# A change to a kernel

A Trainium2 kernel in raw Bass. Each change is traced through the code before it is run; then its result is given, and at the end why.

## The inputs

From the reference program:

~~~python
D_MODEL = 1024
BATCH = 1
SEQ = 256
DEPTH = 2
N_MIXERS = 4
RMS_EPS = 1e-6
D_FF = ((8 * D_MODEL // 3 + 255) // 256) * 256
DA_HEAD_DIM = 64
DA_HEADS = D_MODEL // (2 * DA_HEAD_DIM)
DA_QBLOCK = 128
RT_HEADS = 4
RT_KEY_DIM = D_MODEL // RT_HEADS
RT_VAL_DIM = 2 * RT_KEY_DIM
RT_CHUNK = 128
SG_WIDTH = 3 * D_MODEL
SG_GROUPS = 8
SG_CHUNK = 128
LRU_WIDTH = ((4 * D_MODEL // 3 + 255) // 256) * 256
LRU_BLOCK = 128
LRU_BLOCKS = LRU_WIDTH // LRU_BLOCK
CONV_WIDTH = 4
RG_C = 8.0
DEPTH_2 = 1
CHUNK = 64
N_PAST_CHUNKS = 8
BAND = (N_PAST_CHUNKS + 1) * CHUNK
ATT_HEADS = 8
ATT_HEAD_DIM = 64
ATT_WIDTH = ATT_HEADS * ATT_HEAD_DIM
MAX_REL = 256
N_REL = 2 * MAX_REL + 1
DN_HEADS = 4
DN_HEAD_DIM = 128
DN_WIDTH = DN_HEADS * DN_HEAD_DIM
CONV_K = 4
D_FF_2 = 4 * D_MODEL
EPS = 1e-6
SPLITS = [ATT_WIDTH, 2 * ATT_WIDTH, 3 * ATT_WIDTH,
          3 * ATT_WIDTH + 3 * DN_WIDTH,
          3 * ATT_WIDTH + 4 * DN_WIDTH,
          3 * ATT_WIDTH + 4 * DN_WIDTH + DN_HEADS]
def setup_inputs(seed=0):
    out = dict(first_inputs(seed))
    for name, value in second_inputs(seed + 1).items():
        if name != "x":
            out[name + "_2"] = value
    return out
def setup_inputs(seed=0):
    import zlib
    import numpy as np
    out = dict(_drawn_inputs(seed))
    spreads = {}
    factors = {'ffn1_norm': 2.981,
     'ffn2_norm': 4.856,
     'da_q_gain': 2.907,
     'da_k_gain': 2.851,
     'da_subln': 3.195,
     'rt_subln': 32.218,
     'att_q_gain_2': 3.797,
     'att_k_gain_2': 3.771,
     'att_out_gain_2': 21.867,
     'dn_out_gain_2': 32.512,
     'rel_bias_2': 7.787,
     'dn_a_log_2': 5.125,
     'ffn_norm_gain_2': 8.0}
    for name, (base, spread) in spreads.items():
        noise = np.random.default_rng([zlib.crc32(name.encode()), seed]).standard_normal(out[name].shape)
        drawn = base * np.exp(spread * noise) if base else spread * noise
        out[name] = __import__('jax').numpy.asarray(drawn.astype(out[name].dtype))
    for name, factor in factors.items():
        out[name] = (out[name] * factor).astype(out[name].dtype)
    return out
~~~

## The kernel

This version passes the check below. Parts that the changes do not touch are left out, as marked.

~~~python
from contextlib import ExitStack
import numpy as np
import concourse.bass as bass
from concourse import mybir
ALU = mybir.AluOpType
ACT = mybir.ActivationFunctionType
AX_X = mybir.AxisListType.X
F32 = mybir.dt.float32
F32R = mybir.dt.float32r
P = 128
T = 256
D = 1024
KD = D // P
EPS = 1e-6
RING = 3
BLOCK = 2048
FF = 2816
FFC = FF // 256
# ... lines 19 to 22 left out
CHUNK = 64
# ... lines 24 to 26 left out
LEVELS = 6
# ... lines 28 to 33 left out
C_LEVEL = C_OWN_CUM + CHUNK
C_END = C_LEVEL + LEVELS * CHUNK
def constants():
# ... lines 37 to 45 left out
    for n in range(LEVELS):
# ... lines 47 to 60 left out
def first_then_second_block(nc, A, out):
    ctx = ExitStack()
    with ctx:
        def sb(name, shape, dt=F32):
            return ctx.enter_context(nc.sbuf_tensor(name, shape, dt))
        def sem(name):
            return ctx.enter_context(nc.semaphore(name))
# ... lines 68 to 75 left out
        with nc.sbuf_tensor("relu", [P, 2, 512], F32) as relu:
# ... lines 77 to 159 left out
        def by_pair(ap):
            return ap.rearrange("p (u n) -> p u n", u=8)
        def flat(ap):
            return ap.rearrange("p a b -> p (a b)")
        dn_tok = [by_pair(room[:, s * 1024:s * 1024 + 1024]) for s in range(3)]
        dn_kbe, dn_ktail, dn_vbeta = dn_tok
        dn_AT = by_pair(room[:, free:free + 512])
        dn_attT = by_pair(room[:, 5120:6144])
        dn_X = by_pair(room[:, free + 2048:free + 2560])
        dn_XT = by_pair(flat(conv_v)[:, 0:512])
        dn_LT = by_pair(xg[:, 0, 0:512])
        dn_exprow = by_pair(xg[:, 1, :])
        dn_Y = by_pair(room[:, free + 512:free + 1024])
        halves = [slice(0, CHUNK), slice(CHUNK, P)]
        first_half, second_half = halves
        dn_cross_LT = by_pair(xg[first_half, 0, 512:1024])
        dn_cross_AT = by_pair(flat(conv_v)[first_half, 512:1024])
        dn_XT_whole = by_pair(flat(dn_khT))
        dn_val = room[:, free:free + 512]
        dn_kcT = room[:, free + 2560:free + 3072].rearrange("p (h n) -> p h n", h=4)
        dn_N0 = by_pair(room[:, free + 2560:free + 3072])
# ... lines 181 to 183 left out
        sq8 = by_pair(square)
        dn_MT = [by_pair(square[:, 0:512]), by_pair(square[:, 512:1024])]
        att_y = mx_att[:, 0, :, :]
# ... lines 187 to 206 left out
        bank = [ctx.enter_context(nc.psum_tensor(f"bank{i}", [P, 512], F32)) for i in range(8)]
# ... lines 208 to 270 left out
        mx_tail_lo = sem("mx_tail_lo")
        mx_tail = sem("mx_tail")
        mx_ab = sem("mx_ab")
        mx_abs = sem("mx_abs")
        mx_exp = sem("mx_exp")
        mx_onep = sem("mx_onep")
        mx_ln = sem("mx_ln")
        mx_beta = sem("mx_beta")
        mx_g = sem("mx_g")
        mx_cum = sem("mx_cum")
        mx_dec = sem("mx_dec")
        mx_last = sem("mx_last")
        mx_last_diff = sem("mx_last_diff")
        mx_etail = sem("mx_etail")
        mx_rows = sem("mx_rows")
        mx_diff = sem("mx_diff")
        mx_exprow = sem("mx_exprow")
        mx_masked = sem("mx_masked")
        mx_convw_psum = sem("mx_convw_psum")
        mx_convw = sem("mx_convw")
        mx_conv_in = sem("mx_conv_in")
        mx_zero = sem("mx_zero")
        mx_conv = sem("mx_conv")
        mx_silu = sem("mx_silu")
        mx_tok_psum = sem("mx_tok_psum")
        mx_tok = sem("mx_tok")
        mx_dnsq = sem("mx_dnsq")
        mx_dnss = sem("mx_dnss")
        mx_dnr = sem("mx_dnr")
        mx_dnn = sem("mx_dnn")
        mx_ktail = sem("mx_ktail")
        mx_back_psum = sem("mx_back_psum")
# ... lines 303 to 309 stand in the diff
        mx_Y = sem("mx_Y")
# ... lines 311 to 317 stand in the diff
        mx_cross_LT = sem("mx_cross_LT")
        mx_cross_AT = sem("mx_cross_AT")
        mx_cross_X = sem("mx_cross_X")
        mx_qd = sem("mx_qd")
        mx_KS = sem("mx_KS")
        mx_vnew = sem("mx_vnew")
        mx_O = sem("mx_O")
        mx_SU = sem("mx_SU")
        mx_state = sem("mx_state")
        mx_osq = sem("mx_osq")
        mx_oss = sem("mx_oss")
        mx_or = sem("mx_or")
        mx_gate_gain = sem("mx_gate_gain")
        mx_y = sem("mx_y")
        mx_aT_psum = sem("mx_aT_psum")
        mx_aq = sem("mx_aq")
        mx_ak = sem("mx_ak")
        mx_S = sem("mx_S")
        mx_max = sem("mx_max")
        mx_P = sem("mx_P")
        mx_PT_psum = sem("mx_PT_psum")
        mx_PT = sem("mx_PT")
        mx_AV = sem("mx_AV")
        mx_ao = sem("mx_ao")
        mx_vbeta = sem("mx_vbeta")
        mx_tap = sem("mx_tap")
        mx_aoss = sem("mx_aoss")
        mx_aor = sem("mx_aor")
        mx_ay = sem("mx_ay")
        mx_tail_sb = sem("mx_tail_sb")
        rt_small = sem("rt_small")
        rt_decayed = sem("rt_decayed")
# ... lines 350 to 358 left out
        first = {}
        total = 0
        PHASES = [("ffn0", FFN_BLOCKS), ("da_in", 12), ("da_out", 4), ("ffn1", FFN_BLOCKS),
                  ("ffn2", FFN_BLOCKS), ("rt_in", 24), ("rt_out", 8), ("ffn3", FFN_BLOCKS),
                  ("mix_in", 14), ("mix_out", 4), ("ff2", 4 * FF2C)]
        for name, blocks in PHASES:
            first[name] = total
            total += blocks
        ffn_weights = [(A["ffn1_w_in"][0], A["ffn1_w_out"][0]), (A["ffn2_w_in"][0], A["ffn2_w_out"][0]),
                       (A["ffn1_w_in"][1], A["ffn1_w_out"][1]), (A["ffn2_w_in"][1], A["ffn2_w_out"][1])]
        GAIN_ROW = {0: 0, 3: 8, 1: 16, 4: 24, 2: 32, 5: 40, 6: 48, 7: 56}
        NORM_OF = {"ffn0": 0, "da_in": 1, "ffn1": 2, "ffn2": 3, "rt_in": 4, "ffn3": 5, "mix_in": 6, "ff2": 7}
        SCALES = {0: 1, 2: 2, 3: 3, 5: 5, 7: 6}
        RT_TURNED = 3 * FFC
        MX_TURNED = 4 * FFC + 4
        WHOLE = [0, FFC, 2 * FFC, 3 * FFC + 4, MX_TURNED + 3]
        def piece(tensor, q):
            return tensor[:, q % 2, (q // 2) * 512:(q // 2) * 512 + 512]
        def gain_of(g, k):
            return gain_cols[:, GAIN_ROW[g] + k:GAIN_ROW[g] + k + 1]
        def turned_x(k):
            return bank[4 + k // 4 * 2 + k % 2][:, k % 4 // 2 * T:k % 4 // 2 * T + T]
        def by_four(ap):
            return ap.rearrange("p (k n) -> p k n", k=4)
        last_out = [first[a] + b - 1 for a, b in PHASES
                    if a not in ("da_in", "rt_in", "mix_in")]
        level = [table[:, C_LEVEL + n * CHUNK:C_LEVEL + n * CHUNK + CHUNK].unsqueeze(1).to_broadcast([P, 8, CHUNK])
                 for n in range(LEVELS)]
        cum = table[:, C_CUM:C_CUM + P]
        last_row = table[:, C_LAST:C_LAST + P]
        sum_mask = table[:, C_OWN_CUM:C_OWN_CUM + CHUNK].unsqueeze(1).to_broadcast([P, 8, CHUNK])
        own_idents = table[:, C_OWN_IDENT:C_OWN_IDENT + CHUNK].unsqueeze(1).to_broadcast([P, 8, CHUNK])
# ... lines 391 to 397 stand in the diff
            eng.wait_ge(wt_used, RING + n + 1 + RING * turns)
        block = ctx.enter_context(nc.Block())
        @block.sync
        def _(sp):
            def claim(n, turns):
                sp.wait_ge(lo_ready, n + 1 + RING * turns)
            def load_in_pair(n, w, j, c, turns=0):
                claim(n, turns)
                rows = w.rearrange("(j k p) n -> j p k n", k=4, p=P)[j]
                dst = raw[:, n % RING, :].rearrange("p (k h n) -> p k h n", k=4, h=2)
                for h in range(2):
                    sp.dma_start(dst[:, :, h, :], rows[:, :, bass.ds(c * 256 + h * FF, 256)])\
                        .then_inc(raw_full[n % RING], 16)
            def load_in(n, w, j, col, turns=0):
                claim(n, turns)
                rows = w.rearrange("(j k p) n -> j p k n", k=4, p=P)[j]
                dst = raw[:, n % RING, :].rearrange("p (k n) -> p k n", k=4)
                for h in range(2):
                    sp.dma_start(dst[:, 2 * h:2 * h + 2, :], rows[:, 2 * h:2 * h + 2, bass.ds(col, 512)])\
                        .then_inc(raw_full[n % RING], 16)
            def load_out(n, w, r, turns=0):
                claim(n, turns)
                for h in range(2):
                    sp.dma_start(raw[:, n % RING, h * D:(h + 1) * D], w[bass.ds(r * 256 + h * P, P), :])\
                        .then_inc(raw_full[n % RING], 16)
            def load_first_half(kh):
                rows = ffn_weights[0][0].rearrange("(j k p) n -> j p k n", k=4, p=P)[0]
                dst = raw[:, 0, :].rearrange("p (k h n) -> p k h n", k=4, h=2)
                ks = slice(2 * kh, 2 * kh + 2)
                for h in range(2):
                    sp.dma_start(dst[:, ks, h, :], rows[:, ks, h * FF:h * FF + 256])\
                        .then_inc(raw_full[0] if kh else raw_half, 16)
# ... lines 430 to 438 left out
            def project(n0, w, chunks):
                with sp.Fori(0, chunks // 3) as i:
                    for u in range(6):
                        load_in(n0 + u, w, u % 2, i * 1536 + u // 2 * 512, turns=2 * i)
                for u in range(chunks // 3 * 6, chunks * 2):
# ... lines 444 to 470 left out
            def load_mix():
                w = A["w_in_2"][0].rearrange("(k p) n -> p k n", p=P)
                sp.dma_start(tail_w[:, :, :], w[:, :, 3584:3592]).then_inc(mx_small, 16)
                for dst, src in ((a_log, A["dn_a_log_2"][0]), (dt_bias, A["dn_dt_bias_2"][0])):
                    sp.dma_start(dst[:, :], src.partition_broadcast(P)).then_inc(mx_small, 16)
# ... lines 476 to 502 left out
        def _(act):
# ... lines 504 to 544 left out
            def cross_terms(b, at, ready, dst):
                act.wait_ge(in_done, ready)
                act.activation(dst, bank[at + b][:, T:2 * T], ACT.Copy).then_inc(cross_ready, 1)
            def ffn(f, n0):
                cb = FFC * f
                def silu(c, i=0, at=4):
                    for b in range(4):
# ... lines 552 to 559 left out
                        else:
                            dst = (relu, relu, hid)[b][:, 0, b % 2 * T:b % 2 * T + T]
                            cross_terms(b, at, 3 * (WHOLE[f] + c) + b + 1 + 3 * i, dst)
                def turn(c, i=0, at=0):
# ... lines 564 to 566 left out
                    act.activation(flat(hT_hi[:, at:at + 2, :]), hid[:, 0, :], ACT.Copy).then_inc(ht_hi_ready, 1)
# ... lines 568 to 581 left out
                last = FFC - 2
                turn(0, last)
                split(n0 + 4, turns=last)
                split(n0 + 5, turns=last)
                silu(1, last)
                turn(FFC - 1, at=2)
                split(n0 + 6, turns=last)
                split(n0 + FFN_BLOCKS + 1)
            def ff2(n0):
                def take(c, n_j1, i=0, turns=0, at=4):
                    for b in range(4):
                        dst = relu[:, b // 2, b % 2 * T:b % 2 * T + T]
                        if c and b == 0:
                            act.wait_ge(ht_lo_ready, 44 + 2 * c + 2 * i)
                        if b < 3:
                            cross_terms(b, at, 3 * (WHOLE[4] + c) + b + 1 + 3 * i, dst)
                        else:
                            used(act, n_j1, turns)
                            act.activation(dst, bank[at + 3][:, T:2 * T], ACT.Copy).then_inc(cross_ready, 1)
                def turn(c, n, b, i=0, turns=0):
                    act.wait_ge(hid_ready, 88 + 4 * c + 2 * b + 2 + 4 * i)
                    used(act, n + b, turns)
                    act.activation(flat(hT_hi[:, 2 * b:2 * b + 2, :]), relu[:, b, :], ACT.Copy).then_inc(ht_hi_ready, 1)
# ... lines 605 to 620 left out
            def read_chunk(n0, m0, m, dst, func=ACT.Copy, pair=None):
                for t in range(2):
# ... lines 623 to 629 left out
                    act.activation(dst[:, t, :], src[:, :], func, scale=rstd[:, t:t + 1])\
# ... lines 631 to 724 left out
            def rt():
                n0, n1 = first["rt_in"], first["rt_out"]
                def turned_y(h):
                    dst, _, at = rt_yT[h]
                    for t in range(2):
                        act.wait_ge(yT_psum, 2 * h + t + 1)
                        act.activation(dst[:, at:at + 4, t * P:t * P + P], by_four(bank[(6 if h else 0) + t][:, :]),
# ... lines 732 to 776 left out
            def mix():
# ... lines 778 to 784 left out
                def silu(s):
                    act.wait_ge(mx_conv, 12 * s + 12)
                    act.activation(flat(conv_out[s]), flat(conv_out[s]), ACT.Silu).then_inc(mx_silu, 1)
                def tokens(s):
                    for t in range(2):
                        act.wait_ge(mx_tok_psum, 2 * s + t + 1)
                        act.activation(flat(quarter(dn_tok[s], t)), bank[6 + t][:, :], ACT.Copy)\
                            .then_inc(mx_tok, 1)
                def squares(s):
# ... lines 794 to 796 left out
                    act.activation(flat(sq8), flat(dn_tok[s]), ACT.Square).then_inc(mx_dnsq, 1)
# ... lines 798 to 824 left out
                dst = [mx_att[:, m, :, :] for m in range(3)] + [mx_gate]
                def read(m):
                    read_chunk(n0, 11, m, dst[m - 3], ACT.Silu if m == 6 else ACT.Copy, mx_pair[m])
# ... lines 828 to 886 left out
                act.activation(flat(quarter(dn_exprow, 1)), bank[5][:, :], ACT.Exp).then_inc(mx_exprow, 1)
                act.activation(flat(dn_LT), flat(dn_LT), ACT.Exp).then_inc(mx_exprow, 1)
                for u in range(8):
                    at = u % 4 * P + CHUNK
                    last = act.activation(dn_cross_LT[:, u, :], bank[4 + u // 4][first_half, at:at + CHUNK], ACT.Exp,
                                          bias=neg_dec[first_half, u:u + 1])
                last.then_inc(mx_cross_LT, 1)
# ... lines 894 to 902 left out
                for c in range(2):
                    act.wait_ge(mx_aT_psum, 2 * c + 1)
                    act.activation(flat(qT[:, 2 * c:2 * c + 2, :]), bank[2 - 2 * c][:, :], ACT.Copy, scale=att_gain[:, 0:1])\
# ... lines 906 to 913 left out
                for n in range(1, LEVELS):
                    act.wait_ge(mx_Y, n)
                    act.activation(flat(dn_Y), bank[4][:, :], ACT.Copy).then_inc(mx_Ysb, 1)
                    probabilities(n)
                    if n + 1 == LEVELS:
                        probabilities(6)
                    turned_probabilities(n)
                    if n + 1 == LEVELS:
                        probabilities(7)
                turned_probabilities(6)
                act.wait_ge(mx_Z, 2 * LEVELS - 1)
                act.activation(dn_XT_whole[first_half, :, second_half], by_pair(bank[5][first_half, :]), ACT.Copy,
# ... lines 926 to 929 left out
                for t in range(2):
                    act.activation(relu[:, 0, :], att_y[:, t, :], ACT.Square, accum_out=head_ss[:, t:t + 1])\
                        .then_inc(mx_aoss, 1)
                    act.wait_ge(mx_aoss, t + 1)
                act.wait_ge(mx_val, 2)
# ... lines 935 to 973 left out
        def _(pool):
# ... lines 975 to 979 left out
            def norm(g):
# ... lines 981 to 986 left out
                elif g == 4:
# ... lines 988 to 990 left out
                elif g == 7:
                    pool.wait_ge(rstd_ready, g + 1)
                    pool.tensor_tensor(out_scale[:, :], rstd[:, :], rstd[:, :], ALU.mult).then_inc(scale_ready, 1)
            def da():
# ... lines 995 to 1000 left out
                for part, (h, heads) in enumerate(((0, 5), (5, 2), (7, 1))):
                    pool.tensor_copy(da_bias[part][:, :, 0:P], bias[:, h:h + heads, P:T])
                    last = pool.tensor_copy(da_bias[part][:, :, P:384], bias[:, h:h + heads, :])
                last.then_inc(bias_full, 1)
# ... lines 1005 to 1051 left out
            def mix():
# ... lines 1053 to 1082 left out
                pool.tensor_tensor(quarter(dn_kbe, 1), quarter(dn_tok[1], 1), wide(bed[:, 4:8]), ALU.mult)\
                    .then_inc(mx_ktail, 1)
                pool.tensor_tensor(quarter(dn_ktail, 0), quarter(dn_tok[1], 0), wide(etail[:, 0:4]), ALU.mult)\
# ... lines 1086 to 1090 left out
                pool.memset(dn_XT_whole[second_half, :, first_half], 0.0).then_inc(mx_zero, 1)
                pool.wait_ge(mx_zero, 3)
                pool.tensor_tensor(dn_qhT[:, :, P:T], dn_qhT[:, :, P:T], quarter(dn_exprow, 1), ALU.mult)\
# ... lines 1094 to 1116 left out
        def _(dve):
# ... lines 1118 to 1130 left out
            def ff2(n0):
# ... lines 1132 to 1139 left out
                def turn(c, b, i=0):
                    dve.wait_ge(ht_hi_ready, 44 + 2 * c + b + 1 + 2 * i)
                    dve.tensor_tensor(flat(hT_lo[:, 2 * b:2 * b + 2, :]), relu[:, b, :],
                                      flat(hT_hi[:, 2 * b:2 * b + 2, :]).bitcast(F32), ALU.subtract)\
# ... lines 1144 to 1161 left out
            def biased_maximum(dst, scores, bias, low):
                return dve.tensor_tensor_reduce(dst, scores, bias, -1.0, 3.0e38, ALU.add, ALU.min, low)
# ... lines 1164 to 1207 left out
            def whole(dst, at, b, cross, count):
                dve.wait_ge(cross_ready, count)
                dve.tensor_tensor(dst, bank[at + b][:, 0:T], cross, ALU.add).then_inc(in_taken, 1)
            def ffn(f, n0):
# ... lines 1212 to 1230 left out
                def turn(c, i=0, at=0):
                    dve.wait_ge(ht_hi_ready, cb + c + 1 + i)
                    dve.tensor_tensor(flat(hT_lo[:, at:at + 2, :]), hid[:, 0, :],
                                      flat(hT_hi[:, at:at + 2, :]).bitcast(F32), ALU.subtract).then_inc(ht_lo_ready, 1)
# ... lines 1235 to 1243 left out
                last = FFC - 2
                turn(0, last)
                split(n0 + 4, turns=last)
                split(n0 + 5, turns=last)
                hidden(1, last)
                turn(FFC - 1, at=2)
                split(n0 + 6, turns=last)
            def da():
# ... lines 1252 to 1270 left out
                def mix_maps(h):
# ... lines 1272 to 1276 left out
                    for b in range(2):
                        cols = slice(0, P) if b == 0 else slice(P, 384)
                        last = dve.tensor_scalar(prob1[:, cols], prob[:, h % 2, 1, cols], recip_lam[:, b:b + 1],
                                                 None, ALU.mult)
                        if b:
                            link(last)
# ... lines 1283 to 1369 left out
            def rt():
# ... lines 1371 to 1386 left out
                for m in range(12):
# ... lines 1388 to 1407 left out
                    elif m < 8:
# ... lines 1409 to 1424 left out
            def mix():
# ... lines 1426 to 1451 left out
                def convolve(s, taps=range(1, CONV_K)):
                    if 1 in taps:
                        dve.wait_ge(mx_conv_in, s + 1)
                    for j in taps:
                        for k in range(4):
# ... lines 1457 to 1461 left out
                            dst = conv_out[s][:, k, :]
                            dve.scalar_tensor_tensor(dst, conv_in[:, c, j:j + T], conv_w[:, 12 * j + c:12 * j + c + 1],
                                                     dst, ALU.mult, ALU.add).then_inc(mx_conv, 1)
# ... lines 1465 to 1478 left out
                def split_part(n, h):
# ... lines 1480 to 1482 left out
                    part = dve.tensor_tensor(w_lo[:, n % RING, at], raw[:, n % RING, at], w_hi[:, n % RING, at].bitcast(F32),
# ... lines 1484 to 1486 left out
                def level_mask(n):
                    if n > 2:
                        dve.wait_ge(mx_Y, n - 2)
                    dve.tensor_tensor(dn_MT[n % 2], dn_AT, level[n], ALU.mult).then_inc(mx_MT, 1)
# ... lines 1491 to 1498 left out
                def att_out(g):
# ... lines 1500 to 1502 left out
                    for t in range(2):
                        dve.tensor_tensor(att_y[:, t, g * 256:g * 256 + 256].rearrange("p (g d) -> p g d", d=AT_DH),
# ... lines 1505 to 1542 left out
                dve.wait_ge(mx_rows, 1)
                for b in range(2):
                    for r in halves:
                        last = dve.tensor_tensor(quarter(dn_LT, b)[r], by_four(bank[4 + b][:, :])[r, :, r],
                                                 dec[r, 4 * b:4 * b + 4].unsqueeze(2).to_broadcast([CHUNK, 4, CHUNK]),
                                                 ALU.subtract)
                link(last)
                dve.tensor_scalar(flat(dn_LT), flat(dn_LT), 0.0, None, ALU.min).then_inc(mx_diff, 1)
                split(n0 + 12)
                split(n0 + 13)
                dve.wait_ge(mx_etail, 2)
                link(dve.tensor_tensor(bed, beta, edec, ALU.mult))
                att_sum_squares(2)
                att_sum_squares(3)
                dve.wait_ge(table_full, 32)
                dve.wait_ge(mx_exprow, 2)
                link(dve.tensor_tensor(dn_LT, dn_LT, sum_mask, ALU.mult))
                dve.wait_ge(mx_rows, 2)
                dve.wait_ge(mx_conv, 36)
                dve.tensor_tensor(flat(dn_AT), flat(dn_LT), bank[4][:, :], ALU.mult).then_inc(mx_masked, 1)
                sum_squares(0)
                att_normalise(0)
                att_normalise(1)
                for t in range(2):
                    dve.wait_ge(mx_tok_psum, 4 + t + 1)
                    dve.tensor_tensor(quarter(dn_vbeta, t), by_four(bank[6 + t][:, :]), wide(beta[:, 4 * t:4 * t + 4]), ALU.mult)\
                        .then_inc(mx_vbeta, 1)
                sum_squares(1)
                for s in range(2):
                    dve.wait_ge(mx_dnr, s + 1)
                    dve.wait_ge(mx_tok, 4)
                    dve.tensor_tensor(dn_tok[s], dn_tok[s], wide(dn_rstd[:, s, :]), ALU.mult).then_inc(mx_dnn, 1)
                for c in range(2):
# ... lines 1576 to 1587 stand in the diff
                maxima(1)
                dve.wait_ge(mx_gram, 2)
                for r in halves:
                    own = dve.tensor_tensor(dn_attT[r, :, r], dn_LT[r], by_pair(bank[7][r, :]), ALU.mult)
# ... lines 1592 to 1598 stand in the diff
                    if n == 4:
                        att_out(0)
                    elif n in (2, 3):
                        split_part(n1, n - 2)
# ... lines 1603 to 1614 stand in the diff
                            dve.wait_ge(mx_cross_LT, 1)
                            dve.tensor_tensor(dn_cross_AT, dn_cross_LT, by_pair(bank[7][first_half, :]), ALU.mult)\
                                .then_inc(mx_cross_AT, 1)
                        maxima(n + 1)
                    else:
                        maxima(6)
# ... lines 1621 to 1632 stand in the diff
                dve.wait_ge(mx_Y, LEVELS)
                dve.tensor_tensor(dn_Y[second_half], by_pair(bank[4][second_half, :]),
                                  beta[second_half, :].unsqueeze(2).to_broadcast([CHUNK, 8, CHUNK]), ALU.mult)\
                    .then_inc(mx_inv, 1)
                dve.wait_ge(mx_gram, 4)
                dve.tensor_tensor(dn_attT[first_half, :, second_half], dn_cross_LT, by_pair(bank[7][first_half, :]), ALU.mult)\
                    .then_inc(mx_attT, 1)
                split(n1 + 1)
                att_out(1)
                dve.wait_ge(mx_val, 1)
                dve.tensor_copy(dn_vnew[0], bank[4][:, :]).then_inc(mx_vnew, 1)
                dve.wait_ge(mx_val, 3)
                dve.tensor_copy(flat(dn_kcT), bank[6][:, :]).then_inc(mx_kc, 1)
                dve.wait_ge(mx_SU, 1)
                dve.tensor_copy(dn_state, bank[7][:, :]).then_inc(mx_state, 1)
                dve.wait_ge(mx_aor, 1)
                dve.wait_ge(mx_ao, 4)
                for t in range(2):
                    dve.scalar_tensor_tensor(att_y[:, t, :], att_y[:, t, :], head_rstd[:, t:t + 1], out_gain[:, :],
                                             ALU.mult, ALU.mult).then_inc(mx_ay, 1)
                dve.wait_ge(mx_KS, 1)
                dve.wait_ge(mx_valsb, 1)
                dve.tensor_tensor(dn_vnew[1], dn_val, bank[6][:, :], ALU.subtract).then_inc(mx_vnew, 1)
                def turned_output(p, b):
                    for t in range(2):
                        dve.wait_ge(yT_hi, 8 + 2 * p + t + 1)
                        at = (slice(None), slice(4 * p, 4 * p + 4), slice(t * P, t * P + P))
                        dve.tensor_tensor(xT_lo[at], by_four(bank[b + t][:, :]), xT_hi[at].bitcast(F32), ALU.subtract)\
                            .then_inc(yT_lo, 1)
                turned_output(0, 0)
                for t in range(2):
                    dve.wait_ge(mx_osq, t + 1)
# ... lines 1665 to 1694 left out
        def _(pe):
            def split_product(dst, lT_hi, lT_lo, r_hi, r_lo, start, stop):
                pe.matmul(dst, lT_hi, r_hi, start=start, stop=False)
                pe.matmul(dst, lT_hi, r_lo, start=False, stop=False)
                return pe.matmul(dst, lT_lo, r_hi, start=False, stop=stop)
# ... lines 1700 to 1727 left out
            def out_block(n, lhs, k0, start, stop, turns=0, norm=None, accs=range(4)):
# ... lines 1729 to 1731 left out
                for q in accs:
# ... lines 1733 to 1741 left out
                    elif q == 3:
                        mm.then_inc(wt_used, 1)
            def whole_block(n, j, at, turns=0, norm=None, free=None, row=None):
# ... lines 1745 to 1747 left out
                def uppers(b):
                    for k in range(4):
# ... lines 1750 to 1754 left out
                        else:
                            mm = pe.matmul(bank[at + b][:, :], hi[:, k, b * P:b * P + P], flat(xT[:, 4 * j + k, :, :]),
# ... lines 1757 to 1781 left out
                elif j == 0:
# ... lines 1783 to 1807 left out
            def first_block():
                hi, lo = by_four(w_hi[:, 0, :]), by_four(w_lo[:, 0, :])
                pe.wait_ge(gain_ready, 1)
                for kh in range(2):
# ... lines 1812 to 1817 left out
                    for b in range(4):
                        for k in (2 * kh, 2 * kh + 1):
                            pe.matmul(bank[b][:, :], hi[:, k, b * P:b * P + P], flat(xT[:, k, :, :]), start=k == 0,
# ... lines 1821 to 1864 left out
            def da():
                n0 = first["da_in"]
                def out_part(h, q):
# ... lines 1868 to 1871 left out
                    elif h == 0 and q == 2:
# ... lines 1873 to 1880 left out
                    elif h == DA_H - 1:
                        mm.then_inc(acc_done, 1)
                def half_block(u, t):
                    n, m, j = n0 + u, u // 2, u % 2
                    if t == 0:
# ... lines 1886 to 1889 left out
                        elif j == 0:
# ... lines 1891 to 1898 left out
                    elif j == 1:
# ... lines 1900 to 2004 left out
            def rt():
# ... lines 2006 to 2019 left out
                for m in range(4, 12):
# ... lines 2021 to 2027 left out
                    for j in range(2):
# ... lines 2029 to 2041 left out
                        elif h >= 0:
                            pe.wait_ge(rt_att_lo_ready, h + 1)
                            if h:
                                pe.wait_ge(rt_y, 2 * h)
                            hi, lo = rt_att_hi[:, h % 2, :], rt_att_lo[:, h % 2, :]
                            for b, t, cols, start, stop in ((4, 0, slice(0, P), True, True), (5, 0, slice(P, T), True, False),
                                                            (5, 1, slice(T, 384), False, True)):
                                mm = split_product(bank[b][:, :], hi[:, cols], lo[:, cols], rt_v_hi[h][:, t, :],
                                                   rt_v_lo[h][:, t, :], start, stop)
                            mm.then_inc(o_psum, 1)
                turn_y(1)
                pe.wait_ge(proj_read, 6 + 2 * 14)
                for h in range(RT_H):
                    pe.wait_ge(yT_lo, 2 * h + 2)
                    for r in range(2):
                        out_block(n1 + 2 * h + r, rt_yT[h], rt_yT[h][2] + 2 * r, h == 0 and r == 0, h == 3 and r == 1,
                                  norm=5 if h == 3 and r == 1 else None)
                    if h < 2:
                        turn_y(h + 2)
            def mix():
                n0, n1 = first["mix_in"], first["mix_out"]
                def tail():
                    pe.wait_ge(mx_tail_lo, 1)
                    for k in range(KD):
                        mm = split_product(bank[6][0:8, 0:T], tail_hi[:, k, :], tail_lo[:, k, :], xT_hi[:, k, :],
                                           xT_lo[:, k, :], k == 0, k == KD - 1)
                    mm.then_inc(mx_tail, 1)
                def rows(src, b):
                    for u in range(8):
                        mm = pe.matmul(bank[b + u // 4][:, u % 4 * P:u % 4 * P + P],
                                       src[:, u:u + 1].to_broadcast([P, P]), ident, start=True, stop=True)
                    mm.then_inc(mx_rows, 1)
                def own_rows(src, b):
                    for u in range(8):
                        for r in halves:
# ... lines 2077 to 2084 stand in the diff
                    return mm
                def to_tokens(s):
                    pe.wait_ge(mx_silu, s + 1)
                    for t in range(2):
                        for h in range(4):
                            tr = pe.transpose(bank[6 + t][:, h * P:h * P + P],
                                              conv_out[s][:, h, t * P:t * P + P], ident)
                        tr.then_inc(mx_tok_psum, 1)
                def turn_att(c):
                    for s in range(2):
                        for k in range(2):
                            for t in range(2):
                                at = (2 * c + k) * P
                                tr = pe.transpose(bank[2 - 2 * c + s][:, k * T + t * P:k * T + t * P + P],
                                                  mx_att[:, s, t, at:at + P], ident)
                        tr.then_inc(mx_aT_psum, 1)
                def pair_scores(p):
                    if p:
                        pe.wait_ge(mx_max, 4 * p)
                    rows = [slice(m * AT_DH, (m + 1) * AT_DH) for m in range(2)]
                    for m in range(2):
                        pe.matmul(bank[m][:, 0:P], qT[rows[m], p, 0:P], kT[rows[m], p, 0:P], start=True, stop=False)
                    for m in range(2):
                        pe.matmul(bank[m][:, P:384], qT[rows[m], p, P:T], kT[rows[m], p, :], start=False, stop=True)\
                            .then_inc(mx_S, 1)
                def values(h):
                    pe.wait_ge(mx_P, 2 * h + 2)
                    if h:
                        pe.wait_ge(mx_PT, h)
                    for b in range(3):
                        tr = pe.transpose(bank[2][:, b * P:b * P + P], prob_a[h % 3][:, b * P:b * P + P], ident)
                    tr.then_inc(mx_PT_psum, 1)
                def values_2(h):
                    pe.wait_ge(mx_PT, h + 1)
                    if h == 4:
                        pe.wait_ge(mx_ao, 2)
                    v = mx_att[:, 2, :, h * AT_DH:h * AT_DH + AT_DH]
                    o = [bank[3][:, h % 4 * P + t * AT_DH:h % 4 * P + (t + 1) * AT_DH] for t in range(2)]
                    pe.matmul(o[0], probT[:, 0:P], v[:, 0, :], start=True, stop=True)
                    pe.matmul(o[1], probT[:, P:T], v[:, 0, :], start=True, stop=False)
                    pe.matmul(o[1], probT[:, T:384], v[:, 1, :], start=False, stop=True).then_inc(mx_AV, 1)
# ... lines 2126 to 2131 left out
                def by_head(dst, lhsT, rhs, start=True, stop=True):
                    for h in range(4):
                        at = slice(h * P, h * P + P)
                        mm = pe.matmul(dst[:, at], lhsT[:, h, :], rhs[:, at], start=start and (stop or h == 0),
                                       stop=stop and (start or h == 3))
                    return mm
                def turn_output(p, src, b):
                    for t in range(2):
                        for k in range(4):
                            tr = pe.transpose(bank[b + t][:, k * P:k * P + P], src[:, t, k * P:k * P + P], ident)
                        tr.then_inc(yT_psum, 1)
                for m in range(3):
                    if m == 1:
                        pe.wait_ge(row_ready, 5)
                    elif m == 2:
# ... lines 2147 to 2154 left out
                for m in range(3, 7):
                    for j in range(2):
# ... lines 2157 to 2159 left out
                        elif m == 3:
# ... lines 2161 to 2164 left out
                        elif m == 4 and j == 0:
                            pe.wait_ge(in_taken, 4 * (MX_TURNED + 3))
                        elif m == 4:
# ... lines 2168 to 2170 left out
                        elif m == 5 and j == 0:
# ... lines 2172 to 2175 left out
                        elif m == 5:
                            pe.wait_ge(mx_last_diff, 1)
                            to_tokens(0)
                        elif m == 6 and j == 0:
                            pe.wait_ge(mx_exprow, 1)
                            pe.wait_ge(mx_cross_LT, 1)
                            own_rows(beta, 4)
                            pe.wait_ge(mx_tok, 2)
                            to_tokens(1)
                            pe.wait_ge(proj_read, 6 + 2 * (11 + 5))
                        elif m == 6:
                            pe.wait_ge(mx_tok, 4)
                            to_tokens(2)
                        in_block(n0 + 2 * m + j, j, mx_pair[m] * 2, done=proj_done)
                pe.wait_ge(qk_normed, 12)
                pe.wait_ge(mx_masked, 1)
                pe.wait_ge(proj_read, 6 + 2 * (11 + 6))
                turn_att(0)
                pe.wait_ge(proj_read, 6 + 2 * 18)
                turn_att(1)
                pe.wait_ge(mx_tok, 4)
                pe.wait_ge(mx_vbeta, 2)
                for s in range(2):
                    pe.wait_ge(mx_dnn, s + 1)
                    for t in range(2):
                        for h in range(4):
                            tr = pe.transpose(bank[4 + s * 2 + t][:, h * P:h * P + P], dn_tok[s][:, 4 * t + h, :], ident)
                        tr.then_inc(mx_back_psum, 1)
                pe.wait_ge(mx_aq, 2)
                pe.wait_ge(mx_ak, 2)
                pair_scores(0)
                pe.wait_ge(mx_back, 4)
                for b, rhs in ((4, dn_khT), (7, dn_qhT)):
                    for u in range(8):
                        for r in halves:
                            tok = slice(u // 4 * P + r.start, u // 4 * P + r.stop)
# ... lines 2212 to 2218 stand in the diff
                                       start=True, stop=True)
                mm.then_inc(mx_N0T, 1)
# ... lines 2221 to 2231 stand in the diff
                    if n == 1:
                        pe.wait_ge(mx_attT, 1)
                        cross_gram(dn_khT)
                    elif n == 2:
                        pe.wait_ge(mx_cross_AT, 1)
# ... lines 2237 to 2245 stand in the diff
                        for at, r in (halves, halves[::-1]):
                            if n + 1 < LEVELS or r == first_half:
                                mm = pe.matmul(Z_of(u // 4)[r, u, :], dn_XT[at, u, :], dn_Y[at, u, :],
                                               start=True, stop=True)
# ... lines 2250 to 2274 stand in the diff
                                   start=True, stop=True)
                mm.then_inc(mx_val, 1)
                pe.wait_ge(mx_attT, 2)
                pe.wait_ge(mx_vnew, 1)
                by_head(bank[7], quarter(dn_ktail, 0), dn_vnew[0]).then_inc(mx_SU, 1)
                by_head(bank[4], quarter(dn_attT, 0), dn_vnew[0]).then_inc(mx_O, 1)
# ... lines 2281 to 2291 stand in the diff
                out_block(n1, (xT_hi, xT_lo), 0, True, False)
                out_block(n1 + 1, (xT_hi, xT_lo), 2, False, False, accs=(0,))
                pe.wait_ge(mx_y, 4)
                turn_output(1, dn_y, 6)
                out_block(n1 + 1, (xT_hi, xT_lo), 2, False, False, accs=(1, 2, 3))
                pe.wait_ge(yT_lo, 8 + 4)
                out_block(n1 + 2, (xT_hi, xT_lo), 4, False, False)
                out_block(n1 + 3, (xT_hi, xT_lo), 6, False, True, norm=7)
            pe.sem_inc(wt_used, RING)
            def keep_busy(count):
                for _ in range(count):
                    pe.matmul(bank[0][0:64, 0:64], neghalf[:, :], neghalf[:, :], start=True, stop=True)
            pe.wait_ge(pool_chain, 1)
            keep_busy(14)
            pe.wait_ge(table_full, 16)
            turn_gains(0)
            turn(0, 0)
            keep_busy(8)
            turn(0, 1)
            keep_busy(3)
            ffn(0, first["ffn0"])
            da()
            ffn(1, first["ffn1"])
            ffn(2, first["ffn2"])
            rt()
            ffn(3, first["ffn3"])
            mix()
            ff2(first["ff2"])
USED = ["x", "ffn1_norm", "ffn1_w_in", "ffn1_w_out", "mix_norm", "ffn2_norm", "ffn2_w_in", "ffn2_w_out",
        "da_w_in", "da_q_gain", "da_k_gain", "da_lambda", "da_subln", "da_w_out", "rt_w_in", "rt_subln",
        "rt_w_out", "mix_norm_gain_2", "w_in_2", "att_q_gain_2", "att_k_gain_2", "rel_bias_2",
        "att_out_gain_2", "dn_conv_w_2", "dn_a_log_2", "dn_dt_bias_2", "dn_out_gain_2", "w_out_2",
# ... lines 2324 to 2338 left out
~~~

## The check

Each version is built for the chip and then run in the instruction-level simulator with its race detector on. The run must end, and the outputs must be finite and agree with the reference within bounds. A version can fail by a data race, a semaphore race, a deadlock, NaN or inf, wrong values, a read of memory that it has not written, or a refusal by the build. The simulator fills memory that was never written with NaN and refuses most reads of bytes that still belong to an earlier tile.

## Change 1, to the kernel above

~~~diff
--- before.py
+++ after.py
@@ -303,7 +303,6 @@
         mx_back = sem("mx_back")
         mx_gram = sem("mx_gram")
         mx_attT = sem("mx_attT")
-        mx_N0 = sem("mx_N0")
         mx_N0T = sem("mx_N0T")
         mx_inv0 = sem("mx_inv0")
         mx_MT = sem("mx_MT")
@@ -311,7 +310,6 @@
         mx_Ysb = sem("mx_Ysb")
         mx_Z = sem("mx_Z")
         mx_inv = sem("mx_inv")
-        mx_XT0 = sem("mx_XT0")
         mx_val = sem("mx_val")
         mx_valsb = sem("mx_valsb")
         mx_kc = sem("mx_kc")
@@ -391,7 +389,7 @@
         def quarter(ap, b):
             return ap[:, 4 * b:4 * b + 4, :]
         def Z_of(b):
-            return by_pair(bank[5 - b][:, :])
+            return by_pair(bank[4 + b][:, :])
         def wide(ap):
             return ap.unsqueeze(2).to_broadcast([P, ap.shape[1], P])
         def used(eng, n, turns=0):
@@ -1576,12 +1574,14 @@
                     dve.wait_ge(mx_aT_psum, 2 * c + 2)
                     dve.tensor_scalar(flat(kT[:, 2 * c:2 * c + 2, :]), bank[3 - 2 * c][:, :], att_gain[:, 1:2], None,
                                       ALU.mult).then_inc(mx_ak, 1)
+                dve.wait_ge(mx_masked, 1)
+                dve.tensor_tensor(dn_N0, dn_AT, level[0], ALU.mult).then_inc(mx_inv0, 1)
                 dve.wait_ge(mx_bias, 17)
                 maxima(0)
-                dve.wait_ge(mx_masked, 1)
                 dve.wait_ge(mx_gram, 1)
+                dve.wait_ge(mx_inv0, 1)
+                dve.tensor_tensor(flat(dn_N0), flat(dn_N0), bank[4][:, :], ALU.mult).then_inc(mx_inv0, 1)
                 link(dve.tensor_tensor(flat(dn_AT), flat(dn_AT), bank[4][:, :], ALU.mult))
-                dve.tensor_tensor(dn_N0, dn_AT, level[0], ALU.mult).then_inc(mx_N0, 1)
                 level_mask(1)
                 dve.wait_ge(mx_N0T, 1)
                 dve.tensor_tensor(dn_X, own_idents, by_pair(bank[5][:, :]), ALU.subtract).then_inc(mx_inv0, 1)
@@ -1592,7 +1592,7 @@
                 own.then_inc(mx_attT, 1)
                 for a, b in (halves, halves[::-1]):
                     first_XT = dve.tensor_tensor(dn_XT[b], own_idents[a], dn_N0[a], ALU.subtract)
-                first_XT.then_inc(mx_XT0, 1)
+                first_XT.then_inc(mx_inv0, 1)
                 for n in range(1, LEVELS):
                     if n + 1 < LEVELS:
                         level_mask(n + 1)
@@ -1603,12 +1603,12 @@
                     if n + 1 < LEVELS:
                         for b in range(2):
                             dve.wait_ge(mx_Z, 2 * n - 1 + b)
-                            if n > 1 and not b:
-                                dve.wait_ge(mx_inv, 2 * n - 3)
+                            if n > 1:
+                                dve.wait_ge(mx_inv, 3 * n - 5 + b)
                             new = dve.tensor_tensor(quarter(dn_X, b), quarter(dn_X, b), quarter(Z_of(b), b), ALU.subtract)
-                        new.then_inc(mx_inv, 1)
+                            new.then_inc(mx_inv, 1)
                         if n > 1:
-                            dve.wait_ge(mx_inv, 2 * n - 2)
+                            dve.wait_ge(mx_inv, 3 * n - 3)
                         dve.tensor_tensor(flat(dn_XT), flat(dn_XT), bank[6][:, :], ALU.subtract).then_inc(mx_inv, 1)
                         if n == 1:
                             dve.wait_ge(mx_gram, 3)
@@ -1621,12 +1621,11 @@
                         maxima(7)
                         for b in range(2):
                             dve.wait_ge(mx_Z, 2 * n - 1 + b)
-                            if not b:
-                                dve.wait_ge(mx_inv, 2 * n - 3)
+                            dve.wait_ge(mx_inv, 3 * n - 5 + b)
                             new = dve.tensor_tensor(quarter(dn_X, b)[first_half], quarter(dn_X, b)[first_half],
                                                     quarter(Z_of(b), b)[first_half], ALU.subtract)
-                        new.then_inc(mx_inv, 1)
-                        dve.wait_ge(mx_inv, 2 * n - 2)
+                            new.then_inc(mx_inv, 1)
+                        dve.wait_ge(mx_inv, 3 * n - 3)
                         for r, at in (halves, halves[::-1]):
                             own = dve.tensor_tensor(dn_XT_whole[r, :, r], dn_XT[at], by_pair(bank[6][at, :]), ALU.subtract)
                         own.then_inc(mx_inv, 1)
@@ -2077,8 +2076,8 @@
                             mm = pe.matmul(bank[b][r, u * CHUNK:u * CHUNK + CHUNK], src[:, u:u + 1].to_broadcast([P, CHUNK]),
                                            ident[:, r], start=True, stop=True)
                     mm.then_inc(mx_rows, 1)
-                def crossed_chunks(dst, lhsT, rhs):
-                    for u in range(8):
+                def crossed_chunks(dst, lhsT, rhs, chunks):
+                    for u in chunks:
                         for at, r in (halves, halves[::-1]):
                             mm = pe.matmul(dst[r, u * CHUNK:u * CHUNK + CHUNK], lhsT[at, u, :], rhs[at, u, :],
                                            start=True, stop=True)
@@ -2212,7 +2211,7 @@
                             mm = pe.matmul(bank[b][r, u * CHUNK:u * CHUNK + CHUNK], dn_khT[:, u % 4, tok],
                                            rhs[:, u % 4, tok], start=True, stop=True)
                     mm.then_inc(mx_gram, 1)
-                pe.wait_ge(mx_N0, 1)
+                pe.wait_ge(mx_inv0, 2)
                 for u in range(8):
                     for r in halves:
                         mm = pe.matmul(bank[5][r, u * CHUNK:u * CHUNK + CHUNK], dn_N0[r, u, :], ident[r, r],
@@ -2221,11 +2220,13 @@
                 values(0)
                 for n in range(1, LEVELS):
                     pe.wait_ge(mx_MT, n)
-                    if n == 1:
-                        pe.wait_ge(mx_inv0, 1)
-                    else:
-                        pe.wait_ge(mx_inv, 2 * n - 3)
-                    crossed_chunks(bank[4], dn_MT[n % 2], dn_X).then_inc(mx_Y, 1)
+                    for b in range(2):
+                        if n > 1:
+                            pe.wait_ge(mx_inv, 3 * n - 5 + b)
+                        elif b == 0:
+                            pe.wait_ge(mx_inv0, 3)
+                        last = crossed_chunks(bank[4], dn_MT[n % 2], dn_X, range(4 * b, 4 * b + 4))
+                    last.then_inc(mx_Y, 1)
                     values_2(n - 1)
                     if n % 2:
                         pair_scores((n + 1) // 2)
@@ -2237,9 +2238,9 @@
                         cross_gram(dn_qhT)
                     pe.wait_ge(mx_Ysb, n)
                     if n > 1:
-                        pe.wait_ge(mx_inv, 2 * n - 2)
+                        pe.wait_ge(mx_inv, 3 * n - 3)
                     else:
-                        pe.wait_ge(mx_XT0, 1)
+                        pe.wait_ge(mx_inv0, 4)
                     for u in range(8):
                         for at in halves:
                             pe.matmul(by_pair(bank[6][:, :])[at, u, :], dn_Y[at, u, :], dn_XT[at, u, :], start=True, stop=True)
@@ -2250,25 +2251,25 @@
                         if u % 4 == 3:
                             mm.then_inc(mx_Z, 1)
                     values(n)
-                pe.wait_ge(mx_inv, 2 * LEVELS - 3)
+                pe.wait_ge(mx_inv, 3 * LEVELS - 4)
                 for u in range(8):
                     mm = pe.matmul(bank[4][second_half, u * CHUNK:u * CHUNK + CHUNK], dn_cross_AT[:, u, :],
                                    dn_X[first_half, u, :], start=True, stop=True)
                 mm.then_inc(mx_Y, 1)
                 values_2(5)
                 values(6)
-                pe.wait_ge(mx_inv, 2 * LEVELS - 1)
+                pe.wait_ge(mx_inv, 3 * LEVELS - 2)
                 for u in range(8):
                     mm = pe.matmul(bank[5][first_half, u * CHUNK:u * CHUNK + CHUNK], dn_Y[second_half, u, :],
                                    dn_XT_whole[second_half, u, second_half], start=True, stop=True)
                 mm.then_inc(mx_Z, 1)
                 values_2(6)
                 values(7)
-                values_2(7)
                 pe.wait_ge(mx_zero, 3)
                 pe.wait_ge(mx_cross_X, 1)
-                for t in range(2):
-                    by_head(bank[4 + t], quarter(dn_XT_whole, t), flat(quarter(dn_vbeta, t))).then_inc(mx_val, 1)
+                by_head(bank[4], quarter(dn_XT_whole, 0), flat(quarter(dn_vbeta, 0))).then_inc(mx_val, 1)
+                values_2(7)
+                by_head(bank[5], quarter(dn_XT_whole, 1), flat(quarter(dn_vbeta, 1))).then_inc(mx_val, 1)
                 pe.wait_ge(mx_ktail, 2)
                 for h in range(4):
                     mm = pe.matmul(bank[6][:, h * P:h * P + P], dn_kbe[:, 4 + h, :], dn_XT_whole[:, 4 + h, :],
@@ -2281,11 +2282,11 @@
                 pe.wait_ge(mx_kc, 1)
                 pe.wait_ge(mx_state, 1)
                 by_head(bank[6], dn_kcT, dn_state).then_inc(mx_KS, 1)
-                pe.wait_ge(mx_ay, 2)
-                turn_output(0, att_y, 0)
                 pe.wait_ge(mx_qd, 1)
                 pe.wait_ge(mx_valsb, 1)
                 by_head(bank[5], dn_qhT[:, :, P:T], dn_state, stop=False)
+                pe.wait_ge(mx_ay, 2)
+                turn_output(0, att_y, 0)
                 pe.wait_ge(mx_vnew, 2)
                 by_head(bank[5], quarter(dn_attT, 1), dn_vnew[1], start=False).then_inc(mx_O, 1)
                 pe.wait_ge(yT_lo, 8 + 2)
~~~

### Trace

1. Hunks in order.
- `mx_N0` and `mx_XT0` are removed.
- `Z_of(b)` moves from `bank[5 - b]` to `bank[4 + b]`.
- On DVE, `dn_N0` is masked before `mx_gram` and multiplied by `bank[4]` afterwards. Both steps count on `mx_inv0`.
- The first `dn_XT` also counts on `mx_inv0`.
- Each half of `dn_X` now increments `mx_inv`, so its counts become 3 per level, including the last level.
- `crossed_chunks` takes a range, and PE waits on `mx_inv0` at 2, 3 and 4.
- Y is computed in two halves.
- The later `mx_inv` waits become 14 and 16.
- `values_2(7)` moves between the two `mx_val` products.
- `turn_output(0, att_y, 0)` moves behind the `bank[5]` state product.

2. `mx_inv0` count. DVE increments in this order: masked N0 gives 1, N0 times gram gives 2, `dn_X` gives 3, and `first_XT` gives 4. DVE itself waits for 1 before the second N0 operation, which closes the same-engine read-after-write. PE waits for 2 before it transposes `dn_N0`. DVE waits `mx_N0T` before increment 3, so no later increment can satisfy the wait for 2. Waits 3 and 4 name the last operation in a strict FIFO engine. No other engine is seen to increment the semaphore.

3. Is N0 still the same value? Before, N0 = (AT·gram)·level0. Now it is (AT·level0)·gram, elementwise, and the product commutes. The link'ed `dn_AT` multiply follows the N0 read of `dn_AT`. The DVE wait for 1 completes that read before the overwrite. `level_mask(1)` still reads the linked result. N0 is read again for `first_XT`, after `mx_N0T`, which implies N0 was complete. The value holds.

4. Does the earlier write to `room[:, free+2560:free+3072]` hit a living tenant? `dn_AT` in the same area is already written after `mx_conv` 36, and the new N0 write waits for `mx_masked` 1, so it is behind that. `dn_X`, `dn_Y`, `dn_AT` and `dn_tok` are at other columns. `dn_kcT` aliases it but is written only after `mx_val` 3. The definition of `free` and the buffers placed around it are left out. No printed line reads those bytes between `mx_masked` and `mx_gram`, so nothing shown conflicts.

5. `mx_inv` count. Level n gives 3n-2 and 3n-1 for the X halves, and 3n for XT.
- n=1 gives 1, 2, 3. At n=2, Y waits 1 then 2, and the Z stage waits 3.
- n=3: Y waits 4 and 5, and XT waits 6.
- n=5: Y waits 10 and 11, XT waits 12, and the increments are 13, 14, 15.
- The cross product reads all of X's first half and waits 3·6-4 = 14.
- The beta multiply gives 16, and PE waits 3·6-2 = 16.

The DVE waits 3n-5+b match the same half at the previous level. All increments are from DVE in order. Every count agrees.

6. Does the Z bank swap endanger Y? At level n, PE writes Y in `bank[4]` and ACT copies it out. PE waits `mx_Ysb` n before Z. Z for u=0..3 goes to bank 4 columns 0..255 and u=4..7 to bank 5 columns 256..511. DVE reads `quarter(Z_of(b), b)`, the same columns. PE may still be writing bank 5 while DVE reads bank 4, which is two different banks.

7. The next Y, first half, overwrites bank 4 after `mx_inv` 3n-5, meaning DVE has finished reading Z in bank 4. At that moment DVE may be reading bank 5 for the other half, or bank 6 for XT. Under the old mapping bank 4 held the second half, so an early first-half Y would have met that read. The swap is what keeps the two engines apart. Y's second half reads X chunks 4..7 after 3n-4. Each product has start and stop set, so the Trainium skill's (PSUM) rule that `first_mm` clears bits but no data leaves the already written Y half intact.

8. n=1: bank 4 still holds the gram until both DVE multiplies have read it. PE waits `mx_MT` 1, which comes after both in DVE order. Bank 5 holds the N0 transpose, and DVE read it at `mx_inv0` 3, which PE waits for. Reuse is ordered. `dn_MT` slots: `level_mask(n+1)` waits `mx_Y` n-1, and in the level loop `mx_Y` is incremented only by the last product of range(4, 8), so a slot is not replaced with half of Y still unread. `dn_Y` is rewritten by ACT after `mx_Y` n, and PE completes matmuls in order, so the previous Z readers are done.

9. Last level n=5: Z is written only to `first_half` rows. The cross product writes bank 4 `second_half` after 14, when no Z read is left. ACT's Y copy ended before Z through `mx_Ysb` 5. Then bank 5 `first_half` is written after 16, and `mx_Z` reaches 2·5+1 = 11, which ACT awaits as 2·LEVELS-1.

10. `values_2(7)` move: the first `mx_val` product writes bank 4. Its last reader, the beta multiply, is covered by 16. DVE's `att_out(1)` precedes its wait for `mx_val` 1, and may need the AV of head 7. PE reaches `values_2(7)` after only `mx_zero` and `mx_cross_X`, neither fed by `att_out` in the printed lines. ACT waits `mx_val` 2 only after its attention squares, and those depend on AV 7, which PE issues before the second product. No cycle appears. Bank 5 for the second product was read by ACT before `mx_cross_X`. The AV goes to bank 3.

11. `turn_output` move: could `mx_qd` or `mx_valsb` need the turned output? DVE waits `mx_valsb` before `turned_output(0, 0)`. ACT's wait for `mx_val` 2 stands directly before the left-out lines that should copy bank 5, and the exact order there is not printed. Pool's `dn_qhT` multiply depends on `mx_zero`. `mx_ay` is incremented by DVE before its wait on `mx_KS`, so the later PE wait is satisfiable. The open accumulation is in bank 5, while the transposes use banks 0 and 1. They cannot clear bank 5's bits, since the zero region is one bank.

12. Weighing: no fault was found. The riskiest access is the first Y half into bank 4 while DVE still subtracts the second Z half. It is closed by `pe.wait_ge(mx_inv, 3 * n - 5 + b)` together with `bank[4 + b]`. What remains uncertain is the unseen tenants near `dn_N0` and ACT's unseen order around `mx_valsb`. The forecast is a pass.

Verdict before the run: it passes the check (chance of passing: 87 in 100).

### Result

The version passed the check. It also gave the right result on a Trainium2 chip.

## Why change 1 passed

A near version failed with a data race:

~~~text
PsumBankConflict: PSUM bank conflict (core 0): PE WRITE(bank4) and the earlier DVE READ(bank4) both use PSUM bank 4, partitions 64-95, and nothing orders them: the earlier instruction is DVE instruction #923 and engine PE is only synchronized with DVE instructions through #922.
Prior Instruction I-3932 : DVE TensorTensor wait:S[mx_Z]>=2 out=[dt.float32@room_set+9472:[[12288, 128], [1, 256]]] in=[dt.float32@room_set+9472:[[12288, 128], [1, 256]], dt.float32@bank4_set+256:[[512, 128], [1, 256]]] op=AluOpType.subtract  update:S[mx_inv]++1
[cut]
~~~

From that version to this one:

~~~diff
--- before.py
+++ after.py
@@ -390,5 +390,5 @@
             return ap[:, 4 * b:4 * b + 4, :]
         def Z_of(b):
-            return by_pair(bank[5 - b][:, :])
+            return by_pair(bank[4 + b][:, :])
         def wide(ap):
             return ap.unsqueeze(2).to_broadcast([P, ap.shape[1], P])
~~~

The place most likely to break is the first half of the next Y. PE now writes it into `bank[4]` after only `pe.wait_ge(mx_inv, 3 * n - 5 + b)`; with n = 2 and b = 0 that wait is for 1. DVE has then finished the first half of `dn_X` and may still be reading Z for the second half.

`return by_pair(bank[4 + b][:, :])` keeps this right. Z for b = 0 lies in bank 4 and Z for b = 1 in bank 5, so `mx_inv` 1 means that DVE is done with bank 4, while the read still open is in bank 5.

The near version had `bank[5 - b]`. Its message names DVE instruction #923, waiting `S[mx_Z]>=2`, which is n = 1, b = 1, and reading bank 4 at column 256. PE was synchronised only through #922, the read whose increment meets the wait for 1. The message says that nothing orders PE's write to bank 4 after #923.

The deciding rule is in the message and in the Trainium skill (PSUM): PE and DVE must be ordered per bank and quadrant, even at disjoint columns. The counts hold too: `dn_X` gives 3n - 2 and 3n - 1, `dn_XT` gives 3n, so both Y halves wait for their own half of X.

The trace in hindsight. The forecast was right. Step 7 decided it: it named bank 4 under the old mapping as the second half's bank and said that the swap keeps the engines apart, which the near version's message confirms. Steps 2, 5 and 9 recount correctly: `mx_inv0` 1 to 4, `mx_inv` 13, 14, 15 and 16, `mx_Z` 11. Step 4 rested on the unprinted `free` and on unprinted tenants, step 10 on the unprinted increment of `mx_cross_X` after ACT's printed read of bank 5, and step 11 on the unprinted order around `mx_valsb`. The passing run settles these doubts for this version: no race or deadlock was reported, and the chip gave the right result.

To carry over. When a wait is split so that PE may start after the first half of a DVE update, check which PSUM bank and quadrants the second half still reads: until PE is ordered after that read, its next write must not touch the same bank and quadrant, whatever columns are used.
